# A change to a kernel

A Trainium2 kernel in Tile. Each change is traced through the code before it is run; then its result is given, and at the end why.

## The inputs

From the reference program:

~~~python
D_MODEL = 2048
BATCH = 1
SEQ = 256
DEPTH = 1
N_META = 16
LEAD = 128
N_PAD = LEAD - N_META
MIX_WIDTH = D_MODEL
ATTN_HEADS = 8
ATTN_QK_DIM = 64
ATTN_V_DIM = 2 * ATTN_QK_DIM
ATTN_WIDTH = ATTN_HEADS * ATTN_V_DIM
DN_HEADS = 8
DN_DK = 128
DN_DV = 128
DN_WIDTH = DN_HEADS * DN_DV
CONV_K = 4
CHUNK = 64
Q_BLOCK = 128
FFN_HIDDEN = -(-8 * D_MODEL // (3 * 256)) * 256
EPS = 1e-6
NEG = -1e30
A_Q = ATTN_HEADS * 2 * ATTN_QK_DIM
A_K = ATTN_HEADS * 2 * ATTN_QK_DIM
A_V = ATTN_WIDTH
D_Q = DN_HEADS * DN_DK
D_K = DN_HEADS * DN_DK
D_V = DN_WIDTH
D_Z = DN_WIDTH
D_B = DN_HEADS
D_A = DN_HEADS
COL_SIZES = (A_Q, A_K, A_V, D_Q, D_K, D_V, D_Z, D_B, D_A)
SPLITS = tuple(int(s) for s in np.cumsum(COL_SIZES)[:-1])
IN_COLS = int(sum(COL_SIZES))
CONV_CH = D_Q + D_K + D_V
kernel_name = "hymba_diffattn_gdn_alibi_meta"
_drawn_inputs = setup_inputs
def setup_inputs(seed: int = 0) -> dict:
    key = jax.random.key(seed)
    ks = jax.random.split(key, 20)
    f32 = jnp.float32
    def normal(k, shape, scale):
        return jax.random.normal(k, shape, f32) * scale
    def gain(k, shape):
        return 1.0 + 0.02 * jax.random.normal(k, shape, f32)
    dt = jnp.exp(jax.random.uniform(ks[13], (DEPTH, DN_HEADS), f32,
                                    math.log(1e-3), math.log(1e-1)))
    return {
        "x": normal(ks[0], (BATCH, SEQ, D_MODEL), 1.0),
        "meta_tokens": normal(ks[1], (N_META, D_MODEL), 1.0),
        "attn_norm_w": gain(ks[2], (DEPTH, D_MODEL)),
        "w_in": normal(ks[3], (DEPTH, D_MODEL, IN_COLS), D_MODEL ** -0.5),
        "q_norm_w": gain(ks[4], (DEPTH, ATTN_QK_DIM)),
        "k_norm_w": gain(ks[5], (DEPTH, ATTN_QK_DIM)),
        "lambda_q1": normal(ks[6], (DEPTH, ATTN_QK_DIM), 0.1),
        "lambda_k1": normal(ks[7], (DEPTH, ATTN_QK_DIM), 0.1),
        "lambda_q2": normal(ks[8], (DEPTH, ATTN_QK_DIM), 0.1),
        "lambda_k2": normal(ks[9], (DEPTH, ATTN_QK_DIM), 0.1),
        "subln_w": gain(ks[10], (DEPTH, ATTN_V_DIM)),
        "conv_w": normal(ks[11], (DEPTH, CONV_CH, CONV_K), CONV_K ** -0.5),
        "a_log": jnp.log(jax.random.uniform(ks[12], (DEPTH, DN_HEADS), f32, 1.0, 16.0)),
        "dt_bias": dt + jnp.log(-jnp.expm1(-dt)),
        "o_norm_w": gain(ks[14], (DEPTH, DN_DV)),
        "w_out": normal(ks[15], (DEPTH, MIX_WIDTH, D_MODEL), MIX_WIDTH ** -0.5),
        "ffn_norm_w": gain(ks[16], (DEPTH, D_MODEL)),
        "w_gate": normal(ks[17], (DEPTH, D_MODEL, FFN_HIDDEN), D_MODEL ** -0.5),
        "w_up": normal(ks[18], (DEPTH, D_MODEL, FFN_HIDDEN), D_MODEL ** -0.5),
        "w_down": normal(ks[19], (DEPTH, FFN_HIDDEN, D_MODEL), FFN_HIDDEN ** -0.5),
    }
def setup_inputs(seed=0):
    import zlib
    import numpy as np
    out = dict(_drawn_inputs(seed))
    spreads = {}
    factors = {'q_norm_w': 6.302,
     'k_norm_w': 5.383,
     'lambda_q1': 4.22,
     'lambda_k2': 8.0,
     'subln_w': 4.808,
     'o_norm_w': 7.491,
     'ffn_norm_w': 4.589}
    for name, (base, spread) in spreads.items():
        noise = np.random.default_rng([zlib.crc32(name.encode()), seed]).standard_normal(out[name].shape)
        drawn = base * np.exp(spread * noise) if base else spread * noise
        out[name] = __import__('jax').numpy.asarray(drawn.astype(out[name].dtype))
    for name, factor in factors.items():
        out[name] = (out[name] * factor).astype(out[name].dtype)
    return out
~~~

## The kernel

This version passes the check below. Parts that the changes do not touch are left out, as marked.

~~~python
import math
import numpy as np
import concourse.bass as bass
import concourse.tile as tile
from concourse import mybir
F32 = mybir.dt.float32
F32R = mybir.dt.float32r
AF = mybir.ActivationFunctionType
ALU = mybir.AluOpType
AX = mybir.AxisListType
PSUM = bass.MemoryType.PSUM
P = 128
D = 2048
KT = D // P
META = 16
SEQ = 256
T = META + SEQ
FFN = 5632
H = 8
EPS = 1e-6
LAMBDA_INIT = 0.8 - 0.6 * math.exp(-0.3 * 0)
NCH = FFN // 512
WBA = 16
PLANE = 8 * (16 * P + 16)
NK = (META + P, T)
KC = (0, 72, 144, T)
R1, R2 = 12, 10
WR, WS = 4, 4
WS2 = 2
WHOLE = 8
SEVEN = (2, 4, 6)
PER_STEP = 2
SLOT = 4
WARM = 14
ET = mybir.EngineType
PINNED = {ET.Activation, ET.SP}
C_AQ, C_AK, C_AV, C_DQ, C_DK, C_DV, C_DZ = (1024 * i for i in range(7))
CM = ["ident", "tri_i", "tri_s", "ones", "off16", "bd32",
      "blk", "tri_b", "blk64", "mod16"]
CMI = {n: i for i, n in enumerate(CM)}
def const_masks():
    r = np.arange(P)
    row, col = r[:, None], r[None, :]
    m = {
        "ident": row == col,
        "tri_i": row <= col,
        "tri_s": row > col,
        "ones": row >= 0,
        "blk": row // META == col // META,
        "tri_b": (row // META == col // META) & (row <= col),
        "blk64": row // 64 == col // 64,
        "off16": (row // 32 == col // 32) & (row % 32 < 16) & (col % 32 >= 16),
        "bd32": row // 32 == col // 32,
        "mod16": row % META == col % META,
    }
    m = {k: np.broadcast_to(v, (P, P)).astype(np.float32) for k, v in m.items()}
    return np.ascontiguousarray(np.stack([m[n] for n in CM], axis=1))
def const_dist():
    i = np.arange(P)[:, None]
    out = []
    for qb, nk in ((0, META + P), (1, T)):
        j = np.arange(nk - META)[None, :]
        d = (j - (i + P * qb)).astype(np.float32)
        d = np.where(j <= i + P * qb, d, np.float32(-1e30))
        out.append(np.concatenate([np.zeros((P, META), np.float32), d], axis=1))
    return np.ascontiguousarray(np.concatenate(out, axis=1).astype(np.float32))
PAR = {}
_o = 0
# ... lines 69 to 74 left out
NPAR = _o
class Ring:
    def __init__(self, pool, tag, bufs, words, slot=None):
        self.pool, self.tag, self.bufs, self.words = pool, tag, bufs, words
        self.live, self.n = 0, 0
        self.slot = slot or (lambda: True)
    def now(self, shape=None):
        assert self.live < self.bufs, self.tag
        self.live += 1
        self.n += 1
        t = self.pool.tile([P, self.words], F32, tag=self.tag, bufs=self.bufs, name=f"{self.tag}_{self.n}")
        if shape is None:
            return t
        n = math.prod(shape)
        t = t[:, 0:n]
        if len(shape) == 2:
            t = t.rearrange("p (a b) -> p a b", b=shape[1])
        return t
    def get(self, *shape):
        ok = lambda: self.live < self.bufs and self.slot()
        while not ok():
            yield ok
        return self.now(shape or None)
    def free(self, n=1):
        self.live -= n
class Tasks:
    def __init__(self, per_step):
        self.list, self.t, self.per_step = [], 0, per_step
    def spawn(self, gen, delay=1, urgent=False):
        item = [self.t + delay, gen]
        if urgent:
            i = sum(1 for x in self.list if len(x) == 3)
            self.list.insert(i, item + [1])
        else:
            self.list.append(item)
    def slot(self):
        return self.t % SLOT == 0
    def step(self):
        self.t += 1
        left = 3 * self.per_step if self.slot() else self.per_step
        for item in list(self.list):
            if left == 0:
                break
            w = item[0]
            if callable(w):
                if not w():
                    continue
            elif w > self.t:
                continue
            try:
                r = next(item[1])
                item[0] = r if callable(r) else self.t + r
            except StopIteration:
                self.list.remove(item)
            left -= 1
    def until(self, cond):
        n = 0
        while not cond():
            self.step()
            n += 1
            assert n < 10000, "side work cannot go on"
def layer(tc, xT, aw, x, w_in, w_ba, w_out, w_gate, w_up, w_down, cmask, dist, par, out):
    nc = tc.nc
    V, S, G, PE = nc.vector, nc.scalar, nc.gpsimd, nc.tensor
    def pool(name, bufs=1, space=None):
        cm = tc.tile_pool(name=name, bufs=bufs, **({"space": space} if space else {}))
        return cm, cm.__enter__()
    def bc_last(ap, n):
        return ap.unsqueeze(2).broadcast_to([ap.shape[0], ap.shape[1], n])
    def bc_mid(ap, n):
        return ap.unsqueeze(1).broadcast_to([ap.shape[0], n, ap.shape[1]])
    cm_const, const = pool("const")
    cm_w, wp = pool("wp")
    cm_mm, mmp = pool("mm", 4, PSUM)
    cm_aux, auxp = pool("aux", 4, PSUM)
    cm_big, bigp = pool("big", 4)
    cm_keep, keep = pool("keep")
    cm_d, dpool = pool("dram", 1, bass.MemoryType.DRAM)
    cm_work, wk = pool("work")
    mm = Ring(mmp, "mm", 4, 512)
    tasks = Tasks(PER_STEP)
# ... lines 156 to 162 left out
    def act_table(want):
        if act_set[0] != want:
            S.preload_act_table_set(want)
            act_set[0] = want
    def act(out_, in_, func, **kw):
        act_table("silu_and_others" if func == AF.Silu else "natural_log_exp_and_others")
        S.activation(out_, in_, func, **kw)
    def mark(k, n=1):
        done[k] = done.get(k, 0) + n
    def at_least(k, n):
        return lambda: done.get(k, 0) >= n
    win_v = w_in.rearrange("(kt p) c -> p kt c", p=P)
    wout_v = w_out.rearrange("(kt p) c -> p kt c", p=P)
    wg_v = w_gate.rearrange("(kt p) c -> p kt c", p=P)
    wu_v = w_up.rearrange("(kt p) c -> p kt c", p=P)
    wd_v = w_down.rearrange("(kt p) c -> p kt c", p=P)
    order = []
    CH_IN = []
    for col in (C_DK, C_DV, C_DQ, C_DZ):
        CH_IN += [col + 256 * g for g in range(4)]
    for g in range(4):
        CH_IN += [c + 256 * g for c in (C_AK, C_AQ, C_AV)]
    for i, col in enumerate(CH_IN):
        order += [(win_v[:, 4 * q:4 * q + 4, col:col + 256], 4, 256) for q in range(4)]
    KT_OUT = list(range(H, KT)) + list(range(H))
    for c0 in (0, 2):
        for half in (KT_OUT[:H], KT_OUT[H:]):
            for c in (c0, c0 + 1):
                order += [(wout_v[:, k:k + 2, 512 * c:512 * (c + 1)], 2, 512) for k in half[::2]]
    def w_tile(wv, q, c):
        return wv[:, 2 * q:2 * q + 2, 512 * c:512 * (c + 1)], 2, 512
    for wv in (wg_v, wu_v):
        order += [w_tile(wv, q, 0) for q in range(KT // 2)]
    forms = [("w", i) for i in range(len(order))]
    for c in range(1, NCH):
        for q in range(KT // 2):
            i = len(order)
            order += [w_tile(wv, q, c) for wv in (wg_v, wu_v)]
            forms += [("w", i), ("w", i + 1)] if q not in SEVEN else [("g", i), ("u", i), ("t", i), ("s", i)]
    i = len(order)
    for c in range(4):
        order += [w_tile(wd_v, q, c) for q in range(FFN // P // 2)]
    forms += [("w", j) for j in range(i, len(order))]
    raws, ready, sums_ = {}, {}, {}
    pos = [0, 0, 0, 0]
    more = []
    def load_to(n, parts=1, eng=nc.sync):
        while pos[0] < min(n, len(order)):
            src, a, b = order[pos[0]]
            raw = wp.tile([P, a, b], F32, tag="raw", bufs=WR, name=f"raw{pos[0]}")
            for i in range(0, a, a // parts):
                eng.dma_start(out=raw[:, i:i + a // parts], in_=src[:, i:i + a // parts])
            raws[pos[0]] = raw
            pos[0] += 1
    def split(raw, n, a, b, parts=1, rows=slice(0, None)):
        k = n % (WS + WS2) if more else 0
        if k < WS:
            hi, lo = (wp.tile([P, a, b], F32R, tag=t, bufs=WS, name=f"{t}{n}") for t in ("hi", "lo"))
        else:
            hi, lo = (more[0].tile([P, a, b], F32R, tag=f"{t}2", bufs=WS2, name=f"{t}{n}") for t in ("hi", "lo"))
        for j in range(0, a, a // parts):
            js = slice(j, j + a // parts) if parts > 1 else rows
            S.copy(hi[:, js], raw[:, js])
            V.tensor_tensor(lo[:, js], raw[:, js], hi[:, js], ALU.subtract)
        return hi, lo
    def split_to(n, parts=1):
        while pos[1] < min(n, len(forms)):
            m = pos[1]
            kind, i = forms[m]
            load_to(i + (1 if kind in "wg" else 2))
            src, a, b = order[i]
            if kind in "wg":
                ready[m] = split(raws[i], m, a, b, parts)
                if kind == "w":
                    raws.pop(i)
                    pos[3] += 1
            elif kind == "u":
                g, u = raws[i], raws[i + 1]
                sums_["t"] = more[0].tile([P, 2, 512], F32, tag="sum", bufs=2, name=f"t{i}")
                V.tensor_tensor(sums_["t"][:, 0], u[:, 0], g[:, 0], ALU.subtract)
                V.tensor_tensor(sums_["t"][:, 1], u[:, 1], u[:, 0], ALU.subtract)
                ready[m] = split(u, m, a, b, rows=slice(1, 2))
            elif kind == "t":
                g, u, t = raws.pop(i), raws.pop(i + 1), sums_["t"]
                sums_["s"] = s = more[0].tile([P, 2, 512], F32, tag="sum", bufs=2, name=f"s{i}")
# ... lines 248 to 250 left out
                ready[m] = split(t, m, a, b)
            else:
                ready[m] = split(sums_["s"], m, a, b)
            pos[1] += 1
    def next_w():
        i = pos[2]
        pos[2] += 1
        split_to(i + WS + (WS2 if more else 0))
        load_to(pos[3] + WR - 1)
        return ready.pop(i)
    XCUT = (0, 1, 2, 4, 6, 8, 10, 12, 14, 16)
    xr = [bigp.tile([P, 8, T], F32, tag="big", name=f"xr{i}") for i in range(2)]
    aw_sb = const.tile([P, KT], F32, name="aw_sb")
    nc.sync.dma_start(out=xr[0][:, 0:1, :], in_=xT[:, 0:1, :])
    nc.sync.dma_start(out=aw_sb, in_=aw)
    load_to(1, 2, S)
    act_table("natural_log_exp_and_others")
    zero = wk.tile([P, 512], mybir.dt.bfloat16, name="zero")
    V.memset(zero, 0.0)
    ps = aux.now()
    for _ in range(WARM):
        PE.matmul(ps, zero[:, 0:P], zero, start=True, stop=True)
    aux.free()
    for i, (k0, k1) in enumerate(zip(XCUT, XCUT[1:])):
        if i:
            nc.sync.dma_start(out=xr[k0 // 8][:, k0 % 8:k0 % 8 + k1 - k0, :], in_=xT[:, k0:k1, :])
        if i in (3, 5, 7):
            load_to((i + 1) // 2)
    wba_raw = wk.tile([P, KT, WBA], F32, name="wba_raw")
    ident = const.tile([P, P], F32, name="ident")
    cmsk = wk.tile([P, len(CM) - 1, P], F32, name="cmsk")
    par_sb = const.tile([P, NPAR], F32, name="par_sb")
    dist_sb = wk.tile([P, META + P + T], F32, name="dist_sb")
    def pr(n):
        a, b = PAR[n]
        return par_sb[:, a:b]
    def mk(n):
        return cmsk[:, CMI[n] - 1, :]
    eps_t = const.tile([P, 1], F32, name="eps_t")
    V.memset(eps_t, EPS)
    def rsqrt_fine(dst, src, scale, a):
        t = small(src.shape[1])
        V.tensor_scalar(a, src, scale, EPS, ALU.mult, ALU.add)
        act(dst, a, AF.Ln)
        act(dst, dst, AF.Exp, scale=-0.5)
        V.tensor_tensor(t, a, dst, ALU.mult)
        V.tensor_tensor(t, t, dst, ALU.mult)
        V.tensor_scalar(t, t, -0.5, 1.5, ALU.mult, ALU.add)
        V.tensor_tensor(dst, dst, t, ALU.mult)
    def small(n):
        smalls[0] += 1
        return const.tile([P, 17], F32, tag="small", bufs=6, name=f"small{smalls[0]}")[:, 0:n]
    smalls = [0]
    def rsqrt(dst, src, scale, power=-0.5):
        act(dst, src, AF.Ln, bias=eps_t[0:src.shape[0]], scale=scale)
        act(dst, dst, AF.Exp, scale=power)
    sqs = []
    def square(i):
        sq = r2.now([2, T])
        S.activation(sq, xr[i // 4][:, 2 * (i % 4):2 * (i % 4) + 2, :], AF.Square)
        sqs.append(sq)
        if i:
            V.tensor_tensor(sqs[0], sqs[0], sq, ALU.add)
            r2.free()
    xh = keep.tile([P, KT, T], F32R, tag="xa", bufs=2, name="xh")
    xl = keep.tile([P, KT, T], F32R, tag="xa", bufs=2, name="xl")
    for k in range(KT):
        src, w = xr[k // 8][:, k % 8, :], aw_sb[:, k:k + 1]
        S.activation(xh[:, k, :], src, AF.Copy, scale=w)
        V.scalar_tensor_tensor(xl[:, k, :], src, w, xh[:, k, :], ALU.mult, ALU.subtract)
        if k == 0:
            split_to(1, 2)
            load_to(5)
            for dst, src in ((wba_raw, w_ba), (ident, cmask[:, 0, :]), (cmsk, cmask[:, 1:]), (par_sb, par)):
                nc.sync.dma_start(out=dst, in_=src)
        elif k in (4, 8, 12):
            split_to(k // 4 + 1, 2)
# ... lines 328 to 330 left out
    rbc = wk.tile([P, T], F32, name="rbc")
# ... lines 332 to 338 left out
        ps = yield from aux.get()
# ... lines 340 to 353 left out
    ga = const.tile([P, 17], F32, name="ga")
    gb = const.tile([P, 17], F32, name="gb")
    gah = const.tile([P, 17], F32, name="gah")
    gal = const.tile([P, 17], F32, name="gal")
    eg = const.tile([P, 49], F32, name="eg")
    e_gc, e_gl, e_rem = eg[:, 0:16], eg[:, 16:32], eg[:, 32:49]
    ne_gc = const.tile([P, 16], F32, name="ne_gc")
    nlam = const.tile([P, 1], F32, name="nlam")
    wqk = const.tile([P, 1], F32, name="wqk")
    def gates():
        wba = wk.tile([P, KT, 2 * WBA], F32, name="wba")
# ... lines 365 to 386 left out
        bam = const.tile([META, WBA], F32, name="bam")
        bat = const.tile([P, 2, WBA], F32, name="bat")
# ... lines 389 to 397 left out
        sel = const.tile([P, 2, 8], F32, name="sel")
# ... lines 399 to 403 left out
        t0 = const.tile([P, 17], F32, name="t0")
        t1 = const.tile([P, 17], F32, name="t1")
# ... lines 406 to 409 left out
        lam2 = const.tile([P, 2], F32, name="lam2")
        lt = const.tile([P, 64], F32, name="lt")
# ... lines 412 to 454 left out
    DT = [None] * 5
# ... lines 456 to 463 left out
        ps = yield from aux.get(m, P)
# ... lines 465 to 474 left out
    blk64 = wk.tile([P, P], F32R, name="blk64r")
    V.tensor_copy(blk64, mk("blk64"))
    tri_s = wk.tile([P, P], F32R, name="tri_sr")
    V.tensor_copy(tri_s, mk("tri_s"))
    cwv = pr("conv_w").rearrange("p (c j) -> p c j", j=4)
    def conv_task(which, base, h, ps, t0):
        def run():
# ... lines 482 to 501 left out
            if qkv[which] is None:
                qkv[which] = keep.tile([P, H, T], F32, tag=f"{which}_c", name=f"{which}_c")
# ... lines 504 to 508 left out
    ksq = const.tile([P, 17], F32, name="ksq")
    c1 = const.tile([P, 17], F32, name="c1")
    c2 = const.tile([P, 17], F32, name="c2")
    rq = const.tile([P, 16], F32, name="rq")
    rq2 = const.tile([P, 16], F32, name="rq2")
    kP = wk.tile([P, H, META], F32, name="kP")
# ... lines 515 to 517 left out
        ps = yield from aux.get(4, P)
# ... lines 519 to 530 left out
    def k_scalars():
        yield at_least("gates", 1)
        ssk = const.tile([P, 17], F32, name="ssk")
# ... lines 534 to 540 left out
        ps = yield from aux.get(P)
        PE.transpose(ps, kPf, ident)
        yield 1
        ktm["m"] = wk.tile([P, P], F32, name="ktm_m")
# ... lines 545 to 555 left out
    def q_scalars():
        ssk = const.tile([P, 16], F32, name="ssq")
        for g in range(2):
            yield at_least(f"q{g}", 4)
            yield 3
            for n in range(2):
                yield from sums("q", g, n, ssk)
        yield at_least("z", 8)
        rsqrt_fine(rq, ssk, 1.0, small(16))
        V.tensor_scalar(rq, rq, 128.0 ** -0.5, None, ALU.mult)
        V.tensor_tensor(rq2, rq, rq, ALU.mult)
        mark("rq")
    def expand(dst, src, m, w, mask=None):
        c = P // w
        d = dst.rearrange("p h (c k) -> p h c k", k=w)
        s_ = src.unsqueeze(2).broadcast_to([P, m, c, w])
        mk_ = mask.rearrange("p (c k) -> p c k", k=w).unsqueeze(1).broadcast_to([P, m, c, w])
        V.tensor_tensor(d, s_, mk_, ALU.mult)
    big = {}
    def big_tile(n):
        if n not in big:
            big[n] = bigp.tile([P, 17, P], F32, tag="big", name=n)
        return big[n]
    def inverses(n):
# ... lines 580 to 584 left out
        d = dpool.tile([m, PLANE], F32, tag=f"d{n}", name=f"d{n}")
# ... lines 586 to 602 left out
        e = dpool.tile([q, 256], F32, tag=f"e{n}", name=f"e{n}")
# ... lines 604 to 680 left out
        ps = yield from aux.get(8, 64)
# ... lines 682 to 689 left out
    state = wk.tile([P, H, P], F32, tag="state", name="state")
    def meta_block():
# ... lines 692 to 696 left out
        ps = yield from aux.get(1, P)
# ... lines 698 to 708 left out
        c2m = const.tile([P, 8], F32, name="c2m")
        V.tensor_scalar(c2m, pr("hmask"), c2[:, 16:17], None, ALU.mult)
        yield 1
        ps = yield from aux.get(1, P)
# ... lines 713 to 725 left out
        ps = yield from aux.get(1, P)
# ... lines 727 to 742 left out
    def unit(g, n):
# ... lines 744 to 746 left out
        cs = slice(8 * n + 4 * g, 8 * n + 4 * g + 4)
# ... lines 748 to 754 left out
        ps = yield from aux.get(4, P)
# ... lines 756 to 767 left out
        ps = yield from aux.get(4, P)
# ... lines 769 to 779 left out
        ps = yield from aux.get(4, P)
# ... lines 781 to 788 left out
        ps = yield from aux.get(4, P)
# ... lines 790 to 796 left out
        ps = yield from aux.get(4, P)
# ... lines 798 to 804 left out
        ps = yield from aux.get(4, P)
# ... lines 806 to 822 left out
        ps = yield from aux.get(4, P)
# ... lines 824 to 831 left out
        so = const.tile([P, 4], F32, name=f"so{u}")
# ... lines 833 to 844 left out
        ps = yield from aux.get(4, P)
# ... lines 846 to 853 left out
        for part in ("hi", "lo"):
            if ("d", part) not in mixT:
                mixT["d", part] = bigp.tile([P, H, SEQ], F32R, tag="big", name=f"mix_d_{part}")
        hi, lo = (mixT["d", p][:, 4 * g:4 * g + 4, P * n:P * (n + 1)] for p in ("hi", "lo"))
# ... lines 858 to 862 left out
    sz = wk.tile([P, H, SEQ], F32, tag="sz", name="sz")
    def z_task(h, ps):
        yield at_least("rbc", 1)
        z = yield from r1.get(SEQ)
        V.tensor_tensor(z, ps[:, 0:SEQ], rbc[:, META:T], ALU.mult)
        mm.free()
        yield 1
        act(sz[:, h, :], z, AF.Silu)
        r1.free()
        mark("z")
# ... lines 873 to 892 left out
        hi, lo = hl[:, 0:n], hl[:, T:T + n]
# ... lines 894 to 906 left out
    def ak_task(h, ps):
        k = yield from r1.get(T)
        V.tensor_tensor(k, ps[:, 0:T], rbc, ALU.mult)
        mm.free()
        yield 1
        rk = yield from qk_norm(k, T)
        V.scalar_tensor_tensor(k, k, wqk, rk, ALU.mult, ALU.mult)
        r1.free()
        att["k", h] = k
        mark(f"att{h}")
    def aq_task(h, ps):
        q = yield from r1.get(SEQ)
        V.tensor_tensor(q, ps[:, 0:SEQ], rbc[:, META:T], ALU.mult)
        mm.free()
        yield 1
        rq_ = yield from qk_norm(q, SEQ)
        V.tensor_tensor(q, q, rq_, ALU.mult)
        r1.free()
        att["q", h] = q
        mark(f"att{h}")
        tasks.spawn(attention(h))
    def attention(h):
# ... lines 929 to 945 left out
        sm = const.tile([P, 16], F32, tag="asm", bufs=4, name=f"asm{h}")
# ... lines 947 to 1010 left out
        for part in ("hi", "lo"):
            if ("a", part) not in mixT:
                mixT["a", part] = bigp.tile([P, H, SEQ], F32R, tag="big", name=f"mix_a_{part}")
        hi, lo = mixT["a", "hi"][:, h, :], mixT["a", "lo"][:, h, :]
# ... lines 1015 to 1018 left out
    def proj(t0):
        tasks.until(lambda: mm.live <= 2)
        acc = [mm.now(), mm.now()]
        n = T - t0
        for q in range(4):
            hi, lo = next_w()
            for k in range(4):
                kt = 4 * q + k
                for c in range(2):
                    cs = slice(c * P, (c + 1) * P)
                    for i, (a, b) in enumerate(((hi, xh), (hi, xl), (lo, xh))):
                        PE.matmul(acc[c][:, 0:n], a[:, k, cs], b[:, kt, t0:T],
                                  start=(kt == 0 and i == 0), stop=(kt == KT - 1 and i == 2))
                tasks.step()
        return acc
    def after(acc, make):
        for i in range(2):
            tasks.spawn(make(i, acc[i]), urgent=True)
    tasks.spawn(input_rms(), delay=5)
    tasks.spawn(gates(), delay=10)
    tasks.spawn(k_scalars())
    tasks.spawn(meta_block())
    for n in range(2):
        for g in range(2):
            tasks.spawn(unit(g, n))
        tasks.spawn(inverses(n))
    for g in range(4):
        after(proj(0), lambda i, ps: conv_task("k", 8, 2 * g + i, ps, 0))
    for g in range(4):
        after(proj(0), lambda i, ps: conv_task("v", 16, 2 * g + i, ps, 0))
    tasks.spawn(q_scalars())
    for g in range(4):
        after(proj(META - 4), lambda i, ps: conv_task("q", 0, 2 * g + i, ps, META - 4))
    nc.sync.dma_start(out=dist_sb, in_=dist)
    for g in range(4):
        after(proj(META), lambda i, ps: z_task(2 * g + i, ps))
    for g in range(4):
        after(proj(0), lambda i, ps: ak_task(2 * g + i, ps))
        after(proj(META), lambda i, ps: aq_task(2 * g + i, ps))
        after(proj(0), lambda i, ps: av_task(2 * g + i, ps))
    def stream(kts, lhs, need=None, acc=None, last=True, ring=mm):
        first = acc is None
        if first:
            tasks.until(lambda: ring.live <= 2)
            acc = [ring.now(), ring.now()]
        for i, kt in enumerate(kts):
            if i % 2 == 0:
                hi, lo = next_w()
            if need:
                tasks.until(need(kt))
            for b in range(2):
                ah, al = lhs(kt, b)
                for j, (l, r) in enumerate(((ah, hi), (ah, lo), (al, hi))):
                    PE.matmul(acc[b], l, r[:, i % 2, :], start=(first and i == 0 and j == 0),
                              stop=(last and i == len(kts) - 1 and j == 2))
            tasks.step()
            tasks.step()
        return acc
    def lhs_mix(kt, b):
        n, k = ("a", kt) if kt < H else ("d", kt - H)
        return tuple(mixT[n, p][:, k, P * b:P * (b + 1)] for p in ("hi", "lo"))
    def need_mix(kt):
        return at_least("mix_a", kt + 1) if kt < H else at_least("mix_d", 4)
    tasks.until(at_least("chain", 4))
    x1 = [keep.tile([P, D], F32, tag=t, name=f"x1_{t}") for t in ("k_c", "q_c")]
    for b in range(2):
        nc.sync.dma_start(out=x1[b], in_=x[P * b:P * (b + 1), :])
    uh = keep.tile([P, KT, SEQ], F32R, tag="xa", bufs=2, name="uh")
    ul = keep.tile([P, KT, SEQ], F32R, tag="xa", bufs=2, name="ul")
    s2 = const.tile([P, 2, 4], F32, name="s2")
    rr = const.tile([P, 2], F32, name="rr")
    def out_task(c, b, ps):
        cs = slice(512 * c, 512 * (c + 1))
        V.tensor_tensor(x1[b][:, cs], x1[b][:, cs], ps, ALU.add)
        mm.free()
        yield 1
# ... lines 1095 to 1098 left out
        u = yield from r2.get(4, P)
        ks_ = slice(4 * c, 4 * c + 4)
        bs = slice(P * b, P * (b + 1))
        V.tensor_tensor(u, pst, bc_last(pr("ffn_w")[:, ks_], P), ALU.mult)
        aux.free()
        yield 1
        S.copy(uh[:, ks_, bs], u)
        V.tensor_tensor(ul[:, ks_, bs], u, uh[:, ks_, bs], ALU.subtract)
        mark(f"u{c}")
        yield 2
        S.activation(u.rearrange("p a b -> p (a b)"), x1[b][:, cs], AF.Square, accum_out=s2[:, b, c:c + 1])
        r2.free()
        mark("u")
    for c0 in (0, 2):
        accs = [stream(KT_OUT[:H], lhs_mix, need_mix, last=False) for _ in range(2)]
        for i in range(2):
            stream(KT_OUT[H:], lhs_mix, need_mix, acc=accs[i])
            for b in range(2):
                tasks.spawn(out_task(c0 + i, b, accs[i][b]), urgent=True)
    hT = {}
    fpool = []
    def lhs_u(kt, b):
        return uh[:, kt, P * b:P * (b + 1)], ul[:, kt, P * b:P * (b + 1)]
    def need_u(kt):
        return at_least(f"u{kt // 4}", 2)
    def ffn_rms():
        yield at_least("u", 8)
        ss = small(2)
        V.tensor_reduce(ss, s2, AX.X, ALU.add)
        rsqrt_fine(rr, ss, 1.0 / D, ss)
        mark("rr")
    rings = mm, aux
    x1d = dpool.tile([2, P, D], F32, tag="x1", name="x1d")
    def to_hT(c, b, h_):
        ring = rings[c % 2]
        pst = yield from ring.get(4, P)
        for j in range(4):
            PE.transpose(pst[:, j, :], h_[:, P * j:P * (j + 1)], ident)
        fpool[1].free()
        yield 1
        if c not in hT:
            n = f"hT{c}"
            if c < 4:
                hT[c] = bigp.tile([P, 2, 4, SEQ], F32R, tag="big", name=n)
            elif c < 7:
                hT[c] = keep.tile([P, 2, 4, SEQ], F32R, tag=("v_c", "k_c", "q_c")[c - 4], name=n)
            elif c < WHOLE:
                hT[c] = fpool[0].tile([P, 2, 4, SEQ], F32R, tag=n, name=n)
            else:
                hT[c] = fpool[0].tile([P, 4, SEQ], F32, tag=n, name=n)
        bs = slice(P * b, P * (b + 1))
        if c < WHOLE:
            S.copy(hT[c][:, 0, :, bs], pst)
            V.tensor_tensor(hT[c][:, 1, :, bs], pst, hT[c][:, 0, :, bs], ALU.subtract)
        else:
            S.copy(hT[c][:, :, bs], pst)
        ring.free()
        mark(f"hT{c}")
    def ffn_task(c, b, pg, pu):
        g_ = yield from fpool[1].get(512)
        act(g_, pg, AF.Silu, scale=rr[:, b:b + 1])
        mm.free()
        yield at_least(f"up{c}", 1)
        yield 1
        ps = pu[b]
        V.scalar_tensor_tensor(g_, ps, rr[:, b:b + 1], g_, ALU.mult, ALU.mult)
        mm.free()
        yield 2
        yield from to_hT(c, b, g_)
    sides = {}
    def side_forms(q):
        v = yield from fpool[1].get(2, SEQ)
        w = yield from fpool[1].get(4, P)
        k = slice(2 * q, 2 * q + 2)
        V.tensor_tensor(v, uh[:, k, :], ul[:, k, :], ALU.add)
        a11, a21, a12, a22 = v[:, 0, 0:P], v[:, 0, P:SEQ], v[:, 1, 0:P], v[:, 1, P:SEQ]
        V.tensor_tensor(w[:, 0], a21, a22, ALU.add)
        V.tensor_tensor(w[:, 1], w[:, 0], a11, ALU.subtract)
        V.tensor_tensor(w[:, 2], a11, a21, ALU.subtract)
        V.tensor_tensor(w[:, 3], a12, w[:, 1], ALU.subtract)
        yield 2
        sh, sl = (fpool[0].tile([P, 3, P], F32R, tag=f"{n}{q}", name=f"{n}{q}") for n in ("sh", "sl"))
        h1, l1 = uh[:, 2 * q, P:SEQ], ul[:, 2 * q, P:SEQ]
        S.copy(h1, w[:, 0])
        S.copy(sh, w[:, 1:4])
        yield 1
        V.tensor_tensor(l1, w[:, 0], h1, ALU.subtract)
        V.tensor_tensor(sl, w[:, 1:4], sh, ALU.subtract)
        fpool[1].free(2)
        sides[q] = [(h1, l1)] + [(sh[:, i], sl[:, i]) for i in range(3)]
        mark(f"side{q}")
    def mid_task(c, y, t):
        ring = rings[(c + 1) % 2]
        for _ in range(4):
            t.append((yield from fpool[1].get(512)))
        s1, w12, u3, w22 = t
        S.copy(s1, y[0])
        yield 1
        V.tensor_tensor(w12, y[1], s1, ALU.add)
        V.tensor_tensor(u3, y[2], w12, ALU.add)
        V.tensor_tensor(w22, y[3], u3, ALU.add)
        V.tensor_tensor(w12, y[3], w12, ALU.add)
        ring.free(4)
        mark(f"mid{c}")
    def end_task(c, b, x, t):
        ring = rings[c % 2]
        yield at_least(f"mid{c}", 1)
        g_, h_ = t[2 * b], t[2 * b + 1]
        r_ = rr[:, b:b + 1]
        V.tensor_tensor(g_, x[b], g_, ALU.add)
        ring.free()
        act(g_, g_, AF.Silu, scale=r_)
        yield at_least(f"up{c}", 1)
        yield 1
        V.tensor_tensor(h_, x[2 + b], h_, ALU.add)
        ring.free()
        V.scalar_tensor_tensor(h_, h_, r_, g_, ALU.mult, ALU.mult)
        fpool[1].free()
        yield 10
        yield from to_hT(c, b, h_)
    def chunk(c):
        ring, other = rings[c % 2], rings[(c + 1) % 2]
        tasks.until(lambda: ring.live == 0)
        x = [ring.now() for _ in range(4)]
        y, t = [], []
        n = KT // 2 - len(SEVEN)
        left = {("x", i): 3 * (2 * n + (len(SEVEN) if i < 3 else 0)) for i in range(4)}
        left.update({("y", i): 3 * len(SEVEN) for i in range(4)})
        todo = dict(left)
        def product(bank, a, w):
            for l, r in ((a[0], w[0]), (a[0], w[1]), (a[1], w[0])):
                first, todo[bank] = todo[bank] == left[bank], todo[bank] - 1
                PE.matmul((x if bank[0] == "x" else y)[bank[1]], l, r, start=first, stop=todo[bank] == 0)
        for q in range(KT // 2):
            k = 2 * q
            if q not in SEVEN:
                for col in range(2):
                    hi, lo = next_w()
                    for i in range(2):
                        for b in range(2):
                            product(("x", 2 * col + b), lhs_u(k + i, b), (hi[:, i], lo[:, i]))
                            tasks.step()
                    if q == KT // 2 - 1 and col == 0:
                        for b in range(2):
                            tasks.spawn(end_task(c, b, x, t), urgent=True)
                continue
            if not y:
                tasks.until(lambda: other.live == 0)
                y += [other.now() for _ in range(4)]
            tasks.until(at_least(f"side{q}", 1))
            s1, s2_, s3, s4 = sides[q]
            plan = (((("y", 0), lhs_u(k, 0), 0), (("x", 0), lhs_u(k + 1, 0), 1)), ((("x", 2), s4, 1),),
                    ((("y", 3), s1, 0), (("y", 2), s3, 1)), ((("y", 1), s2_, 0), (("x", 1), lhs_u(k + 1, 1), 1)))
            for part in plan:
                hi, lo = next_w()
                for bank, a, i in part:
                    product(bank, a, (hi[:, i], lo[:, i]))
                    tasks.step()
            if q == SEVEN[-1]:
                tasks.spawn(mid_task(c, y, t), urgent=True)
        mark(f"up{c}")
    def keep_x1():
        yield at_least("u", 8)
        for b in range(2):
            nc.sync.dma_start(out=x1d[b], in_=x1[b])
    tasks.spawn(ffn_rms())
    tasks.spawn(keep_x1())
    pg = stream(range(KT), lhs_u, need_u)
    tasks.until(lambda: not tasks.list)
    cm_work.__exit__(None, None, None)
    cm_f, fp = pool("ffn")
    fpool[:] = [fp, Ring(fp, "gact", 4, 512)]
    more.append(fp)
    pu = []
    for b in range(2):
        tasks.spawn(ffn_task(0, b, pg[b], pu), urgent=True)
    pu += stream(range(KT - 4), lhs_u, last=False)
    for q in SEVEN:
        tasks.spawn(side_forms(q))
    stream(range(KT - 4, KT), lhs_u, acc=pu)
    mark("up0")
    for c in range(1, NCH):
        chunk(c)
    def whole(c):
        yield at_least(f"hT{c}", 2)
        h = hT[c]
        if c < NCH - 1:
            if "hl" not in hT:
                hT["hl"] = keep.tile([P, NCH - 1 - WHOLE, 2, 4, SEQ], F32R, tag="xa", bufs=2, name="hT_hl")
            hi, lo = (hT["hl"][:, c - WHOLE, i] for i in range(2))
        else:
            hi, lo = (fpool[0].tile([P, 4, SEQ], F32R, tag="sum", bufs=2, name=f"hT_{n}") for n in ("hi", "lo"))
        S.copy(hi, h)
        yield 1
        V.tensor_tensor(lo, h, hi, ALU.subtract)
        hT[c] = hi, lo
        mark(f"hT{c}")
    x1n = []
    def fetch_x1():
        x1n.append(keep.tile([P, 2, D], F32, tag="xa", bufs=2, name="x1n"))
        for b in range(2):
            nc.sync.dma_start(out=x1n[0][:, b], in_=x1d[b])
        yield 1
    def lhs_h(kt, b):
        t = hT[kt // 4]
        bs = slice(P * b, P * (b + 1))
        if kt // 4 < WHOLE:
            return tuple(t[:, i, kt % 4, bs] for i in range(2))
        return tuple(t[i][:, kt % 4, bs] for i in range(2))
    def need_h(kt):
        return at_least(f"hT{kt // 4}", 2 if kt // 4 < WHOLE else 3)
    def down_task(c, b, ps, ring):
        parts = 1 if c < 3 else 2
        w = 512 // parts
        for i in range(parts):
            cs = slice(512 * c + w * i, 512 * c + w * (i + 1))
            V.tensor_tensor(x1n[0][:, b, cs], x1n[0][:, b, cs], ps[:, w * i:w * (i + 1)], ALU.add)
            nc.sync.dma_start(out=out[P * b:P * (b + 1), cs], in_=x1n[0][:, b, cs])
        ring.free()
        yield 1
    for c in range(WHOLE, NCH):
        tasks.spawn(whole(c), delay=8)
    tasks.spawn(fetch_x1(), delay=16)
    for c in range(4):
        ring = rings[(c + 1) % 2]
        acc = stream(range(FFN // P), lhs_h, need_h, ring=ring)
        for b in range(2):
            tasks.spawn(down_task(c, b, acc[b], ring), urgent=True)
    tasks.until(lambda: not tasks.list)
    cm_order.__exit__(None, None, None)
    for cm in (cm_f, cm_d, cm_keep, cm_big, cm_aux, cm_mm, cm_w, cm_const):
        cm.__exit__(None, None, None)
_ORDER = ["xT", "aw", "x", "w_in", "w_ba", "w_out", "w_gate", "w_up", "w_down", "cmask", "dist", "par"]
def lay_out(inp):
    f = {k: np.asarray(v) for k, v in inp.items()}
    x, meta = f["x"][0], f["meta_tokens"]
    xn = np.concatenate([meta, x], axis=0)
# ... lines 1336 to 1339 left out
    cols = {
        "ffn_w": f["ffn_norm_w"][0].reshape(KT, P).T,
        "conv_w": f["conv_w"][0].reshape(24, P, 4).transpose(1, 0, 2).reshape(P, 96),
        "qn": np.tile(f["q_norm_w"][0], 2)[:, None],
        "kn": np.tile(f["k_norm_w"][0], 2)[:, None],
# ... lines 1345 to 1351 left out
    for n, k in (("dtb", "dt_bias"), ("alog", "a_log")):
        v = f[k][0]
        cols[n] = np.concatenate([np.broadcast_to(np.tile(v, 2), (P, 16)), np.repeat(v, META)[:, None]], axis=1)
# ... lines 1355 to 1357 left out
    a = {
        "xT": xn.T.reshape(KT, P, T).transpose(1, 0, 2),
        "aw": f["attn_norm_w"][0].reshape(KT, P).T,
        "x": x,
        "w_in": w_in,
        "w_ba": wba.reshape(KT, P, WBA).transpose(1, 0, 2),
        "w_out": f["w_out"][0],
        "w_gate": f["w_gate"][0],
# ... lines 1366 to 1370 left out
    }
    return {k: np.ascontiguousarray(a[k]) for k in _ORDER}
def kernel(**inputs):
    import concourse.bacc as bacc
# ... lines 1375 to 1377 left out
    for name, a in lay_out(inputs).items():
        arrays[f"in_{name}_dram"] = a
        args.append(nc.dram_tensor(f"in_{name}_dram", a.shape, mybir.dt.from_np(a.dtype), kind="ExternalInput").ap())
    args.append(nc.dram_tensor("out_0_dram", (SEQ, D), F32, kind="ExternalOutput").ap())
    with tile.TileContext(nc) as tc:
        layer(tc, *args)
    r = run_bass_kernel_spmd(nc, [arrays], core_ids=[0])
    return r.results[0]["out_0_dram"].reshape(1, SEQ, D)
~~~

## The check

Each version is built for the chip and then run in the instruction-level simulator with its race detector on. The run must end, and the outputs must be finite and agree with the reference within bounds. A version can fail by a data race, a semaphore race, a deadlock, NaN or inf, wrong values, a read of memory that it has not written, or a refusal by the build. The simulator fills memory that was never written with NaN and refuses most reads of bytes that still belong to an earlier tile. Tile gives a tile its slot at its first write; tiles of one tag take their slots in the order in which the code first writes them, while other ready work may be reordered; a deadlock over slots is found when the kernel is built.

## Change 1, to the kernel above

~~~diff
--- before.py
+++ after.py
@@ -28,7 +28,8 @@
 WR, WS = 4, 4
 WS2 = 2
 WHOLE = 8
-SEVEN = (2, 4, 6)
+SEVEN = (2, 5)
+DSEVEN = (4, 6, 8, 10, 12)
 PER_STEP = 2
 SLOT = 4
 WARM = 14
@@ -199,10 +200,11 @@
             i = len(order)
             order += [w_tile(wv, q, c) for wv in (wg_v, wu_v)]
             forms += [("w", i), ("w", i + 1)] if q not in SEVEN else [("g", i), ("u", i), ("t", i), ("s", i)]
-    i = len(order)
-    for c in range(4):
-        order += [w_tile(wd_v, q, c) for q in range(FFN // P // 2)]
-    forms += [("w", j) for j in range(i, len(order))]
+    for c in (0, 2):
+        for q in range(FFN // P // 2):
+            i = len(order)
+            order += [w_tile(wd_v, q, c + j) for j in range(2)]
+            forms += [("w", i), ("w", i + 1)] if q not in DSEVEN else [("g", i), ("u", i), ("t", i), ("s", i)]
     raws, ready, sums_ = {}, {}, {}
     pos = [0, 0, 0, 0]
     more = []
@@ -1166,27 +1168,27 @@
         yield 2
         yield from to_hT(c, b, g_)
     sides = {}
-    def side_forms(q):
+    def side_forms(key, h, l, sh, sl):
         v = yield from fpool[1].get(2, SEQ)
         w = yield from fpool[1].get(4, P)
-        k = slice(2 * q, 2 * q + 2)
-        V.tensor_tensor(v, uh[:, k, :], ul[:, k, :], ALU.add)
+        V.tensor_tensor(v, h, l, ALU.add)
         a11, a21, a12, a22 = v[:, 0, 0:P], v[:, 0, P:SEQ], v[:, 1, 0:P], v[:, 1, P:SEQ]
         V.tensor_tensor(w[:, 0], a21, a22, ALU.add)
         V.tensor_tensor(w[:, 1], w[:, 0], a11, ALU.subtract)
         V.tensor_tensor(w[:, 2], a11, a21, ALU.subtract)
         V.tensor_tensor(w[:, 3], a12, w[:, 1], ALU.subtract)
         yield 2
-        sh, sl = (fpool[0].tile([P, 3, P], F32R, tag=f"{n}{q}", name=f"{n}{q}") for n in ("sh", "sl"))
-        h1, l1 = uh[:, 2 * q, P:SEQ], ul[:, 2 * q, P:SEQ]
+        h1, l1 = h[:, 0, P:SEQ], l[:, 0, P:SEQ]
         S.copy(h1, w[:, 0])
         S.copy(sh, w[:, 1:4])
         yield 1
         V.tensor_tensor(l1, w[:, 0], h1, ALU.subtract)
         V.tensor_tensor(sl, w[:, 1:4], sh, ALU.subtract)
         fpool[1].free(2)
-        sides[q] = [(h1, l1)] + [(sh[:, i], sl[:, i]) for i in range(3)]
-        mark(f"side{q}")
+        sides[key] = [(h1, l1)] + [(sh[:, i], sl[:, i]) for i in range(3)]
+        mark(f"side{key}")
+    def side_tiles(i):
+        return [fpool[0].tile([P, 3, P], F32R, tag=f"{n}{i}", name=f"{n}{i}") for n in ("sh", "sl")]
     def mid_task(c, y, t):
         ring = rings[(c + 1) % 2]
         for _ in range(4):
@@ -1216,46 +1218,54 @@
         fpool[1].free()
         yield 10
         yield from to_hT(c, b, h_)
-    def chunk(c):
+    def block(c, name, nq, seven, lhs, need, mid, end):
         ring, other = rings[c % 2], rings[(c + 1) % 2]
         tasks.until(lambda: ring.live == 0)
         x = [ring.now() for _ in range(4)]
-        y, t = [], []
-        n = KT // 2 - len(SEVEN)
-        left = {("x", i): 3 * (2 * n + (len(SEVEN) if i < 3 else 0)) for i in range(4)}
-        left.update({("y", i): 3 * len(SEVEN) for i in range(4)})
+        y = []
+        n = nq - len(seven)
+        left = {("x", i): 3 * (2 * n + (len(seven) if i < 3 else 0)) for i in range(4)}
+        left.update({("y", i): 3 * len(seven) for i in range(4)})
         todo = dict(left)
         def product(bank, a, w):
             for l, r in ((a[0], w[0]), (a[0], w[1]), (a[1], w[0])):
                 first, todo[bank] = todo[bank] == left[bank], todo[bank] - 1
                 PE.matmul((x if bank[0] == "x" else y)[bank[1]], l, r, start=first, stop=todo[bank] == 0)
-        for q in range(KT // 2):
+        for q in range(nq):
             k = 2 * q
-            if q not in SEVEN:
+            if need:
+                tasks.until(need(k))
+            if q not in seven:
                 for col in range(2):
                     hi, lo = next_w()
                     for i in range(2):
                         for b in range(2):
-                            product(("x", 2 * col + b), lhs_u(k + i, b), (hi[:, i], lo[:, i]))
+                            product(("x", 2 * col + b), lhs(k + i, b), (hi[:, i], lo[:, i]))
                             tasks.step()
-                    if q == KT // 2 - 1 and col == 0:
-                        for b in range(2):
-                            tasks.spawn(end_task(c, b, x, t), urgent=True)
+                    if q == nq - 1:
+                        end(col, x)
                 continue
             if not y:
                 tasks.until(lambda: other.live == 0)
                 y += [other.now() for _ in range(4)]
-            tasks.until(at_least(f"side{q}", 1))
-            s1, s2_, s3, s4 = sides[q]
-            plan = (((("y", 0), lhs_u(k, 0), 0), (("x", 0), lhs_u(k + 1, 0), 1)), ((("x", 2), s4, 1),),
-                    ((("y", 3), s1, 0), (("y", 2), s3, 1)), ((("y", 1), s2_, 0), (("x", 1), lhs_u(k + 1, 1), 1)))
+            tasks.until(at_least(f"side{(name, q)}", 1))
+            s1, s2_, s3, s4 = sides[name, q]
+            plan = (((("y", 0), lhs(k, 0), 0), (("x", 0), lhs(k + 1, 0), 1)), ((("x", 2), s4, 1),),
+                    ((("y", 3), s1, 0), (("y", 2), s3, 1)), ((("y", 1), s2_, 0), (("x", 1), lhs(k + 1, 1), 1)))
             for part in plan:
                 hi, lo = next_w()
                 for bank, a, i in part:
                     product(bank, a, (hi[:, i], lo[:, i]))
                     tasks.step()
-            if q == SEVEN[-1]:
-                tasks.spawn(mid_task(c, y, t), urgent=True)
+            if q == seven[-1]:
+                mid(y)
+    def chunk(c):
+        t = []
+        def end(col, x):
+            if col == 0:
+                for b in range(2):
+                    tasks.spawn(end_task(c, b, x, t), urgent=True)
+        block(c, "u", KT // 2, SEVEN, lhs_u, None, lambda y: tasks.spawn(mid_task(c, y, t), urgent=True), end)
         mark(f"up{c}")
     def keep_x1():
         yield at_least("u", 8)
@@ -1273,8 +1283,9 @@
     for b in range(2):
         tasks.spawn(ffn_task(0, b, pg[b], pu), urgent=True)
     pu += stream(range(KT - 4), lhs_u, last=False)
-    for q in SEVEN:
-        tasks.spawn(side_forms(q))
+    for i, q in enumerate(SEVEN):
+        k = slice(2 * q, 2 * q + 2)
+        tasks.spawn(side_forms(("u", q), uh[:, k, :], ul[:, k, :], *side_tiles(i)))
     stream(range(KT - 4, KT), lhs_u, acc=pu)
     mark("up0")
     for c in range(1, NCH):
@@ -1294,10 +1305,13 @@
         hT[c] = hi, lo
         mark(f"hT{c}")
     x1n = []
-    def fetch_x1():
-        x1n.append(keep.tile([P, 2, D], F32, tag="xa", bufs=2, name="x1n"))
+    NX = 2 * D // 2
+    xs_ = keep.tile([P, KT * T], F32, tag="xa", bufs=2, name="x1n")
+    def fetch_x1(p):
+        x1n[:] = [xs_[:, 0:NX].rearrange("p (b c) -> p b c", b=2)]
         for b in range(2):
-            nc.sync.dma_start(out=x1n[0][:, b], in_=x1d[b])
+            nc.sync.dma_start(out=x1n[0][:, b], in_=x1d[b][:, 1024 * p:1024 * (p + 1)])
+        mark("x1n")
         yield 1
     def lhs_h(kt, b):
         t = hT[kt // 4]
@@ -1307,23 +1321,52 @@
         return tuple(t[i][:, kt % 4, bs] for i in range(2))
     def need_h(kt):
         return at_least(f"hT{kt // 4}", 2 if kt // 4 < WHOLE else 3)
-    def down_task(c, b, ps, ring):
-        parts = 1 if c < 3 else 2
+    def down_mid(p, y):
+        yield at_least("x1n", p + 1)
+        ring = rings[(NCH + p + 1) % 2]
+        s1 = yield from fpool[1].get(512)
+        u2 = yield from fpool[1].get(512)
+        u3 = yield from fpool[1].get(512)
+        S.copy(s1, y[0])
+        yield 1
+        V.tensor_tensor(u2, y[1], s1, ALU.add)
+        V.tensor_tensor(u3, y[2], u2, ALU.add)
+        for b, c, t in ((0, 1, y[3]), (1, 1, y[3]), (0, 1, u2), (1, 1, u3), (0, 0, s1), (1, 0, u3)):
+            r_ = x1n[0][:, b, 512 * c:512 * (c + 1)]
+            V.tensor_tensor(r_, r_, t, ALU.add)
+        ring.free(4)
+        fpool[1].free(3)
+        mark("mid_d")
+    def down_end(p, b, c, ps):
+        yield at_least("mid_d", p + 1)
+        parts = 1 if (p, c) != (1, 1) else 2
         w = 512 // parts
         for i in range(parts):
             cs = slice(512 * c + w * i, 512 * c + w * (i + 1))
-            V.tensor_tensor(x1n[0][:, b, cs], x1n[0][:, b, cs], ps[:, w * i:w * (i + 1)], ALU.add)
-            nc.sync.dma_start(out=out[P * b:P * (b + 1), cs], in_=x1n[0][:, b, cs])
-        ring.free()
-        yield 1
+            r_ = x1n[0][:, b, cs]
+            V.tensor_tensor(r_, r_, ps[:, w * i:w * (i + 1)], ALU.add)
+            nc.sync.dma_start(out=out[P * b:P * (b + 1), 1024 * p + cs.start:1024 * p + cs.stop], in_=r_)
+        rings[(NCH + p) % 2].free()
+    for i, q in enumerate(DSEVEN):
+        if i < len(SEVEN):
+            sh, sl = side_tiles(i)
+        else:
+            o = NX + 6 * P * (i - len(SEVEN))
+            sh, sl = (xs_[:, o + 3 * P * j:o + 3 * P * (j + 1)].bitcast(F32R).rearrange("p (a b) -> p a b", b=P)
+                      for j in range(2))
+        k = slice(2 * q % 4, 2 * q % 4 + 2)
+        tasks.spawn(side_forms(("h", q), hT[q // 2][:, 0, k, :], hT[q // 2][:, 1, k, :], sh, sl), delay=4)
     for c in range(WHOLE, NCH):
         tasks.spawn(whole(c), delay=8)
-    tasks.spawn(fetch_x1(), delay=16)
-    for c in range(4):
-        ring = rings[(c + 1) % 2]
-        acc = stream(range(FFN // P), lhs_h, need_h, ring=ring)
-        for b in range(2):
-            tasks.spawn(down_task(c, b, acc[b], ring), urgent=True)
+    tasks.spawn(fetch_x1(0), delay=16)
+    for p in range(2):
+        def end(col, x):
+            for b in range(2):
+                tasks.spawn(down_end(p, b, col, x[2 * col + b]), urgent=True)
+        block(NCH + p, "h", FFN // P // 2, DSEVEN, lhs_h, need_h,
+              lambda y: tasks.spawn(down_mid(p, y), urgent=True), end)
+        if p == 0:
+            tasks.spawn(fetch_x1(1), delay=12)
     tasks.until(lambda: not tasks.list)
     cm_order.__exit__(None, None, None)
     for cm in (cm_f, cm_d, cm_keep, cm_big, cm_aux, cm_mm, cm_w, cm_const):
~~~

### Trace

1. The hunks in order.
 - Constants: `SEVEN` becomes (2, 5), and `DSEVEN = (4, 6, 8, 10, 12)` is new.
 - `order`/`forms`: the w_down tiles are paired by column chunk over 22 q values, with g/u/t/s forms at DSEVEN. These go through `split_to` and its tags raw, hi, lo, hi2, lo2 and `sum`.
 - `side_forms` takes a key, operands and destinations. `side_tiles(i)` uses tags sh{i}, sl{i}.
 - `chunk` becomes `block`, with callbacks and optional `need`.
 - The u side forms use side_tiles 0 and 1.
 - `xs_` is a [P, 4352] tile of tag `xa`; `fetch_x1(p)` loads half the columns.
 - `down_mid` and `down_end` replace `down_task`, using both PSUM rings and gact.
 - The h side forms use hT[2..6] and parts of `xs_`. The two down passes are block(11) and block(12).

2. Forms order against consumption. At an ordinary q, `block` takes two `next_w()`: column c, then c+1. The order list gives tile (q, c), then (q, c+1). At a seven-q it takes four: g, u, t, s. Per pass that is 17*2 + 5*4 = 54 forms, which matches what the generator appends. `w_tile(wd_v, q, c + j)` covers rows 2q and 2q+1, matching `k = 2 * q`. The pairing agrees.

3. Does the new `xs_` layout fit? NX = 2*2048//2 = 2048 words. Side index i = 2, 3, 4 gives o = 2048, 2816, 3584; the last end is 3584 + 768 = 4352 = 16*272. x1n is [P, 2, 1024] in words 0 to 2047. There is no overlap and no overrun.

4. Are the h side operands right? For q = 4, hT[2] has kt = 8, and `2 * q % 4` = 0, so k = 0:2. Likewise 12 gives hT[6], kt = 24, slice 0:2. These tiles are [P, 2, 4, SEQ] because c < 7. `h1` overwrites row 0, columns P:SEQ, the block (k, b=1). Of the hT tile, the plan reads only `lhs(k, 0)`, `lhs(k + 1, 0)`, `lhs(k + 1, 1)` and s1, so the overwrite costs nothing, and both passes use the modified form.

5. Does the combination give the product? With S1 = a21+a22, S2 = S1-a11, S3 = a11-a21, S4 = a12-S2: y0 is a11*b11, y1 is S2*t, y2 is S3*s, y3 is S1*u. `down_mid` forms u2 = y1+y0 and u3 = u2+y2. Output (0,0) gets y0, (1,0) gets u3, (0,1) gets u2+y3, (1,1) gets u3+y3. `mid_task` combines them as s1, u3, y3+w12, y3+u3, the same sums. Values agree.

6. Could the gact ring stall the tasks? It has four buffers. Each `side_forms` asks for v then w with no yield between when space exists. If one holds v alone, it stands earlier in the list than its peers and is tried first when a buffer frees. Outstanding holders from `end_task(10)` free theirs there and in `to_hT`; about 32 steps (q = 0..3, 8 each) pass before block(11) takes the other ring at q = 4. `down_mid` wants three buffers, after the side marks for all DSEVEN have been reached. No stall is evident on the usual step counts.

7. PSUM rings: block(11) has x on rings[1] and y on rings[0]; `down_mid` frees rings[(12+p)%2], `down_end` frees rings[(11+p)%2]. Those match `ring, other`. block(12) waits `ring.live == 0` on rings[0], freed by down_mid(0), and takes y on rings[1] after down_end(0). `fetch_x1(1)` is delayed by 12 after the pass, behind the urgent `down_end(0)` tasks; its DMA is traced after their reads and stores.

8. Next, tag `sum`, which has `bufs=2`. Writers before the change were t and s in `split_to`, only for chunks 1 to 10, and then in `whole(10)`:
 `hi, lo = (fpool[0].tile([P, 4, SEQ], F32R, tag="sum", bufs=2, ...))`.
 That line lies between hunks and is unchanged. It took both slots for the rest of the kernel, and earlier nothing used t/s forms in the down stream. Now `forms` contains u and t kinds for w_down, and `kind == "u"` does `more[0].tile([P, 2, 512], F32, tag="sum", bufs=2, name=f"t{i}")`, followed by the s tile under kind "t". How long do the two owners overlap?

9. Lifetimes. hT10 must have been marked three times, the last by `whole(10)`, before pass 0 reaches q = 20, since `need_h(40)` asks for `at_least("hT10", 3)`. So hT_hi and hT_lo are first written no later than pass 0, q = 20. Their matmul readers are `lhs_h(40..43, b)` at q = 20, 21 of pass 0 and again at q = 20, 21 of pass 1. The hT entry is never remade, so both slots remain owned until the last matmuls of pass 1.

10. Pass 1 forms. The split runs at most six forms ahead (`i + WS + WS2`). Pass 0 has 54 forms, and pass 1 q = 4 has its u form at number 54 + 9 of the down list. It is therefore split during pass 1 (form index near 57 consumed), after hT_hi was first written. Tile t needs a `sum` slot at its first write, `V.tensor_tensor(sums_["t"][:, 0], ...)`. Both slots belong to hT_hi and hT_lo, so it waits for the q = 21 matmuls of pass 1.

11. Can those matmuls run without t? The q = 20, 21 products accumulate into x banks 0 to 3. Bank ("x", 2) also receives the s4 product with the u form at q = 4, whose low part is written after t in program order. ("x", 1) receives b[2q+1] with the t form: `(("y", 1), s2_, 0), (("x", 1), lhs(k + 1, 1), 1)` uses the last part, split from s or t. Those writes precede q = 20 in the same accumulation group and same bank, so they are ordered before it. The wait is: t's slot → q = 21 matmul → q = 4 matmul on that bank → split of t or s → t's slot. This is a cycle in every order that respects the bank.

12. Could pass 0 already meet it? `whole(10)` is spawned with delay 8, so it probably writes hT_hi early in pass 0, with t/s of q = 6 and later still to come. The same cycle then closes in pass 0. Either way it closes.

13. Remaining places. Reuse of sh0/sh1 from u to h waits only on finished chunk 10 readers. `xs_` and hT_hl take the two `xa` slots after uh and ul, whose readers end with chunk 10. The F32R bitcast views are written as F32R by `S.copy` and VectorE. Of the omitted lines, 248 to 250 in `split_to` likely fill s; the printed lines already allocate t and s from `sum`.

14. Weighing: arithmetic, indices, PSUM rings and `xs_` all close. The `sum` tag does not: two tiles live to the end of pass 1 hold both slots, while pass 1 itself needs those slots earlier. It does not depend on timing. The forecast is a slot deadlock, found when the kernel is built.

Verdict before the run: it deadlocks (chance of passing: 4 in 100).

### Result

The version deadlocked.

~~~text
DeadlockException: Deadlock detected!
Tile raw332_10456 (needed by I-10457, InstDMACopy from kernel.py::216) is waiting for a slot of tag 'raw' of pool 'wp' (bufs=4); all of that tag's slots are held by raw328_10279, raw329_10308, raw330_10337, raw331_10454.
Tile hT_lo_10419 (needed by I-10435, InstTensorTensor from kernel.py::1304) is waiting for a slot of tag 'sum' of pool 'ffn' (bufs=2); all of that tag's slots are held by hT_hi_10418, t328_10423.
If the tiles on a line above must be live at the same time, raise bufs= for their tag or give some of them another tag.
  line 1425, in kernel: with tile.TileContext(nc) as tc:
~~~

## Trying a fix

Steps 8 to 12 found it; step 12's pass 0 case is what closed. The `sum` line has `hT_hi` and `t328` holding both slots and `hT_lo` waiting; the `raw` line is its backlog. 328 is 320 + 8, the pass 0 pair at q = 4.

~~~diff
--- before.py
+++ after.py
@@ -1299,5 +1299,5 @@
             hi, lo = (hT["hl"][:, c - WHOLE, i] for i in range(2))
         else:
-            hi, lo = (fpool[0].tile([P, 4, SEQ], F32R, tag="sum", bufs=2, name=f"hT_{n}") for n in ("hi", "lo"))
+            hi, lo = (fpool[0].tile([P, 4, SEQ], F32R, tag=f"hT{WHOLE + i}", name=f"hT_{n}") for i, n in enumerate(("hi", "lo")))
         S.copy(hi, h)
         yield 1
~~~

The `sum` slots return to t and s alone. `hT_hi` and `hT_lo` take the slots of the unsplit chunks 8 and 9, each 1024 words, so no space is added. They wait only for `whole(8)` and `whole(9)` to read those chunks into `hT["hl"]`, which needs an `xa` slot freed after chunk 10. A later fault in pass 1 or in the accuracy of the five combined products could still show, but the printed sums and ring counts agree. Chance of passing: 82 in 100.

The patched version was refused by the build.

~~~text
DOES NOT COMPILE: [INTERNAL_ERROR] [NCC_INLA001] Unhandled exception with message: === BIR verification failed ===
Reason: Instruction output is consumed by FP32r matmult I-10690 but is not rounded to FP32r
Instruction: I-10906
Opcode: TensorTensor
Instruction Source: (TensorTensor: I-10906)Source Kernel "kernel:"File "kernel.py",line 1336
Output index: 0
Argument AP:
Access Pattern: [[4352,128],[1,512]]
Offset: 512
Memory Location: {x1n_10266}@SB<0,105888>(128x17408)#Internal DebugInfo: <x1n_10266||[128, 4352]>
[cut]
~~~

### A second try, on top of the first

The first fault is gone; the refusal is a second one that it hid, though the first patch left it in place. The message names location `x1n`, 4352 words wide, and a TensorTensor output of 512 words at offset 512: the residual add `V.tensor_tensor(r_, r_, t, ALU.add)` of `down_mid`. Those words lie below NX = 2048, so no side form overlaps them, yet the verifier judges the whole location: the `bitcast(F32R)` side forms in `xs_` feed FP32r matmuls, so the F32 residual may not share the tile. The message is cut after this instruction, but the loads and `down_end` write there too. Rounding the residual would lose precision. The repair exchanges owners: `xs_` becomes F32R and takes `hT_hi` and `hT_lo`, exactly 2048 words, and the residual halves take the slots of `hT8` and `hT9`.

~~~diff
--- before.py
+++ after.py
@@ -1299,5 +1299,5 @@
             hi, lo = (hT["hl"][:, c - WHOLE, i] for i in range(2))
         else:
-            hi, lo = (fpool[0].tile([P, 4, SEQ], F32R, tag=f"hT{WHOLE + i}", name=f"hT_{n}") for i, n in enumerate(("hi", "lo")))
+            hi, lo = (xs_[:, 4 * SEQ * i:4 * SEQ * (i + 1)].rearrange("p (a b) -> p a b", b=SEQ) for i in range(2))
         S.copy(hi, h)
         yield 1
@@ -1307,9 +1307,9 @@
     x1n = []
     NX = 2 * D // 2
-    xs_ = keep.tile([P, KT * T], F32, tag="xa", bufs=2, name="x1n")
+    xs_ = keep.tile([P, KT * T], F32R, tag="xa", bufs=2, name="xs")
     def fetch_x1(p):
-        x1n[:] = [xs_[:, 0:NX].rearrange("p (b c) -> p b c", b=2)]
+        x1n[:] = [fpool[0].tile([P, D // 2], F32, tag=f"hT{WHOLE + b}", name=f"x1n{p}_{b}") for b in range(2)]
         for b in range(2):
-            nc.sync.dma_start(out=x1n[0][:, b], in_=x1d[b][:, 1024 * p:1024 * (p + 1)])
+            nc.sync.dma_start(out=x1n[b], in_=x1d[b][:, 1024 * p:1024 * (p + 1)])
         mark("x1n")
         yield 1
@@ -1333,5 +1333,5 @@
         V.tensor_tensor(u3, y[2], u2, ALU.add)
         for b, c, t in ((0, 1, y[3]), (1, 1, y[3]), (0, 1, u2), (1, 1, u3), (0, 0, s1), (1, 0, u3)):
-            r_ = x1n[0][:, b, 512 * c:512 * (c + 1)]
+            r_ = x1n[b][:, 512 * c:512 * (c + 1)]
             V.tensor_tensor(r_, r_, t, ALU.add)
         ring.free(4)
@@ -1344,5 +1344,5 @@
         for i in range(parts):
             cs = slice(512 * c + w * i, 512 * c + w * (i + 1))
-            r_ = x1n[0][:, b, cs]
+            r_ = x1n[b][:, cs]
             V.tensor_tensor(r_, r_, ps[:, w * i:w * (i + 1)], ALU.add)
             nc.sync.dma_start(out=out[P * b:P * (b + 1), 1024 * p + cs.start:1024 * p + cs.stop], in_=r_)
@@ -1353,5 +1353,5 @@
         else:
             o = NX + 6 * P * (i - len(SEVEN))
-            sh, sl = (xs_[:, o + 3 * P * j:o + 3 * P * (j + 1)].bitcast(F32R).rearrange("p (a b) -> p a b", b=P)
+            sh, sl = (xs_[:, o + 3 * P * j:o + 3 * P * (j + 1)].rearrange("p (a b) -> p a b", b=P)
                       for j in range(2))
         k = slice(2 * q % 4, 2 * q % 4 + 2)
~~~

Every writer of `xs_` now outputs F32R, and the residual has locations that no matmul reads. The space total is unchanged: 2048 + 2304 = 4352 words in `xs_`, 1024 in each of the two reused slots. The loads of the second half wait for the first half's stores, all traced before them, so no cycle appears. What remains is another refusal behind the cut message, or the accuracy of the combined down products. Chance of passing: 85 in 100.

The patched version passed the check.

The pass confirms that both faults are gone for the check: `sum` serves only t and s, and no F32 write lands in `xs_`. The patched version was not run on a chip. The patch cures the faults and keeps all of `DSEVEN`. In exchange, the first residual load waits for `whole(8)` and `whole(9)` to read chunks 8 and 9, and `hT_hi` and `hT_lo` now depend on an `xa` slot.

## Why change 1 failed

A tile waits for a free slot of its tag, as the deadlock message says, and so tiles held until the last matmuls of both down passes cannot share the two slots of `sum` with a stream that still needs both. At the stop `hT_hi` could not be freed, because the subtraction that writes `hT_lo` reads it and was itself waiting for a slot. That `t328` kept the other slot because s is filled from it, and is first written after `hT_lo`, is likely, but it rests on left-out lines 248 to 250. The kernel before the change had the same line in `whole`, protected because no t or s form followed chunk 10.

The second rule comes from the build's refusal: a TensorTensor output in a location that feeds an FP32r matmul must be rounded to FP32r, and the judged words were not ones that a matmul reads. Before the change this was kept, because `x1n` was a tile of its own that no matmul read.

On a chip. The build stops while the instructions are being ordered, so no program exists and nothing reaches a chip.

The trace in hindsight. The forecast of a slot deadlock was right. Steps 8 to 11 found the tag and the competing tiles, though their picture of both slots held by `hT_hi` and `hT_lo` was not the state at the stop.

Step 5's "y1 is S2*t, y2 is S3*s, y3 is S1*u" is false for the forms: `plan` feeds y2 and y3 from the third form, t, and y1 from the fourth, s. Step 11's '("x", 1) receives b[2q+1] with the t form' is false too: it is the s form.

Step 12 left open whether pass 0 would meet the cycle and named q = 6; the stop came at the pair of q = 4 of pass 0, before the cycle of step 10. Step 12's "The same cycle" is false of the stop, where `hT_lo` waited and t held a slot, so the first try's "step 12's pass 0 case is what closed" holds for the pass alone. Step 6's question about the gact ring is answered for tracing: the message comes from the scheduling on leaving `tile.TileContext`, so `layer` had been traced to its end without the assertion "side work cannot go on".

Step 13 was right that the bitcast views are written as F32R, but it missed that the F32 residual in the same tile is judged with them. So step 14's claim that `xs_` closes was false, and the build refused it once the deadlock was gone. Step 13's account of left-out lines 248 to 250 is an inference. The patched version passed, which also bears out step 14's view that the arithmetic and the PSUM rings close.

To carry over. When a streamed form is extended to a later phase, list every tile that shares its scratch tag and note how long each is read. While the long-lived tiles hold their slots, the tag must still have a slot for every tile that the stream holds at once. When two uses are packed into one tile, check the dtype that each one writes as well as the words: the build refused a compute instruction's F32 output in a tile that feeds FP32r matmuls, although no matmul read those words.
